# A change to a kernel

A Trainium2 kernel in Tile. Each change is traced through the code before it is run; then its result is given, and at the end why.

## The inputs

From the reference program:

~~~python
D_MODEL = 1024
BATCH = 1
SEQ = 2048
DEPTH = 1
GRID_W = 64
CTX_LEN = 256
D_LRU = 1024
LRU_HEADS = 16
LRU_HEAD_DIM = D_LRU // LRU_HEADS
CONV_WIDTH = 4
CONV_PAD = (2, 1)
LRU_C = 8.0
D_POOL = 512
POOL_WINDOWS = (2, 4, 8, 16)
POOL_GROUP = D_POOL // len(POOL_WINDOWS)
D_FF = 4 * D_MODEL
N_BRANCH = 2
D_IN = 2 * D_LRU + D_POOL + N_BRANCH * D_MODEL
IN_SPLITS = (D_LRU, 2 * D_LRU, 2 * D_LRU + D_POOL)
N_MOD = 6
EPS = 1e-6
kernel_name = "hybrid_rglru_pool_dit_block"
_drawn_inputs = setup_inputs
def setup_inputs(seed: int = 0) -> dict:
    key = jax.random.key(seed)
    ks = jax.random.split(key, 24)
    f32 = jnp.float32
    D, L_ = D_MODEL, DEPTH
    def nrm(k, shape, scale):
        return jax.random.normal(k, shape, f32) * scale
    u = jax.random.uniform(ks[15], (L_, 2, D_LRU), f32, minval=0.9, maxval=0.999)
    return {
        "x": nrm(ks[0], (BATCH, SEQ, D), 1.0),
        "c": nrm(ks[1], (BATCH, D), 1.0),
        "ctx": nrm(ks[2], (BATCH, CTX_LEN, D), 1.0),
        "c_ctx": nrm(ks[3], (D,), 1.0),
        "w_ada": nrm(ks[4], (L_, D, N_MOD * D), 0.5 * D ** -0.5),
        "b_ada": nrm(ks[5], (L_, N_MOD * D), 0.02),
        "norm1_g": 1.0 + nrm(ks[6], (L_, D), 0.05),
        "norm2_g": 1.0 + nrm(ks[7], (L_, D), 0.05),
        "w_in": nrm(ks[8], (L_, D, D_IN), D ** -0.5),
        "conv_w": nrm(ks[9], (L_, CONV_WIDTH, D_LRU), CONV_WIDTH ** -0.5),
        "conv_b": nrm(ks[10], (L_, D_LRU), 0.02),
        "lru_w_r": nrm(ks[11], (L_, 2, LRU_HEADS, LRU_HEAD_DIM, LRU_HEAD_DIM), LRU_HEAD_DIM ** -0.5),
        "lru_b_r": nrm(ks[12], (L_, 2, D_LRU), 0.02),
        "lru_w_i": nrm(ks[13], (L_, 2, LRU_HEADS, LRU_HEAD_DIM, LRU_HEAD_DIM), LRU_HEAD_DIM ** -0.5),
        "lru_b_i": nrm(ks[14], (L_, 2, D_LRU), 0.02),
        "lru_lambda": jnp.log(u) - jnp.log1p(-u),
        "w_lru_out": nrm(ks[16], (L_, D_LRU, D), D_LRU ** -0.5),
        "pool_w": nrm(ks[17], (L_, len(POOL_WINDOWS), POOL_GROUP, POOL_GROUP), POOL_GROUP ** -0.5),
        "pool_scale": 1.0 + nrm(ks[18], (L_, D_POOL), 0.1),
        "w_pool_out": nrm(ks[19], (L_, D_POOL, D), D_POOL ** -0.5),
        "w_o": nrm(ks[20], (L_, D, D), D ** -0.5),
        "mlp_w1": nrm(ks[21], (L_, D, D_FF), D ** -0.5),
        "mlp_w2": nrm(ks[22], (L_, D_FF, D), D_FF ** -0.5),
        "final_g": 1.0 + nrm(ks[23], (D,), 0.05),
    }
def setup_inputs(seed=0):
    import zlib
    import numpy as np
    out = dict(_drawn_inputs(seed))
    spreads = {}
    factors = {'ctx': 8.0,
     'c_ctx': 4.294,
     'norm1_g': 3.902,
     'conv_b': 5.538,
     'lru_b_r': 29.634,
     'lru_b_i': 24.97,
     'pool_scale': 3.932,
     'norm2_g': 8.0}
    for name, (base, spread) in spreads.items():
        noise = np.random.default_rng([zlib.crc32(name.encode()), seed]).standard_normal(out[name].shape)
        drawn = base * np.exp(spread * noise) if base else spread * noise
        out[name] = __import__('jax').numpy.asarray(drawn.astype(out[name].dtype))
    for name, factor in factors.items():
        out[name] = (out[name] * factor).astype(out[name].dtype)
    return out
~~~

## The kernel

This version passes the check below. Parts that the changes do not touch are left out, as marked.

~~~python
from contextlib import ExitStack
import concourse.bass as bass
import concourse.tile as tile
from concourse import mybir
from concourse._compat import with_exitstack
F32 = mybir.dt.float32
F16 = mybir.dt.float16
I32 = mybir.dt.int32
AF = mybir.ActivationFunctionType
OP = mybir.AluOpType
AX = mybir.AxisListType
PSUM = bass.MemoryType.PSUM
DRAM = bass.MemoryType.DRAM
ABSMAX = bass.bass_isa.ReduceOp.absmax
P = 128
D = 1024
KT = 8
NB = 4
BW = 512
T = 2048
TC = 256
CO = 2056
L = CO + TC
# ... lines 24 to 27 left out
VC = {}
# ... lines 29 to 34 left out
GW = (342, 342, 340)
GT = (0, 684, 1368)
GMAX = max(GW)
HB = 512
@with_exitstack
def block_kernel(ctx: ExitStack, tc: tile.TileContext, a):
    nc = tc.nc
    V, S, G, TE = nc.vector, nc.scalar, nc.gpsimd, nc.tensor
    def pool(name, bufs, **kw):
        return tc.tile_pool(name=name, bufs=bufs, **kw)
    ctx.enter_context(tc.manual_schedule(engines={mybir.EngineType.SP}))
    cp = ctx.enter_context(pool("const", 1))
    sm = ctx.enter_context(pool("small", 4))
# ... lines 48 to 53 stand in the diff
    def ptile():
        return psum.tile([P, BW], F32, name="mm")
    def mm3(ps, ws, xs):
        n = 3 * len(ws)
        c = 0
        for (wh, wl), (xh, xl) in zip(ws, xs):
# ... lines 60 to 62 left out
    def scale_of(m, k, up=14):
        with tc.high_priority(offset=PRIO):
            return scale_of_(m, k, up)
    def scale_of_(m, k, up):
        g = sm.tile([P, k], F32, name=f"sc_g{k}")
        G.partition_all_reduce(g, m, P, ABSMAX)
        e = sm.tile([P, k], I32, name=f"sc_e{k}")
        V.tensor_scalar(e, g.bitcast(I32), 0x7F800000, None, op0=OP.bitwise_and)
        inv = sm.tile([P, k], F32, name=f"sc_inv{k}", bufs=8 if k == 1 else 4)
# ... lines 72 to 75 left out
    def absmax(out, x):
        V.tensor_reduce(out, x, axis=AX.X, op=OP.max, apply_absolute_value=True)
    def split(hi, lo, x, s):
        S.activation(hi, x, AF.Copy, scale=s)
        V.scalar_tensor_tensor(lo, x, s, hi, op0=OP.mult, op1=OP.subtract)
    def mul_small(x, y, k, name):
        o = sm.tile([P, k], F32, name=name)
        V.tensor_scalar(o, x, y, None, op0=OP.mult)
        return o
    def prep(srcs, joint=False, w16=None):
        k = len(srcs)
        raws, m = [], sm.tile([P, k], F32, name=f"wm{k}")
        for i, src in enumerate(srcs):
# ... lines 89 to 93 left out
        if joint:
            mj = sm.tile([P, 1], F32, name="wmj")
            V.tensor_reduce(mj, m, axis=AX.X, op=OP.max)
            m = mj
        s, inv = scale_of(m, 1 if joint else k)
# ... lines 99 to 113 left out
    def vc(name):
        o, w = VC[name]
        return vec[:, o:o + w]
    def vcol(name, i):
        o, _ = VC[name]
        return vec[:, o + i:o + i + 1]
    sil = cp.tile([P, KT, 2], F32, name="sil")
    sg = cp.tile([P, 16], F32, name="sg")
# ... lines 122 to 131 left out
    V.tensor_scalar(sp_z, sp_e, 2.0, None, op0=OP.add)
    V.reciprocal(sp_z, sp_z)
    V.tensor_tensor(sp_z, sp_z, sp_e, op=OP.mult)
    sp_q = cp.tile([P, 16], F32, name="sp_q")
    V.tensor_tensor(sp_q, sp_z, sp_z, op=OP.mult)
    sp_h = cp.tile([P, 16], F32, name="sp_h")
    V.memset(sp_h, 2.0 / 21)
    for k in (19, 17, 15, 13, 11, 9, 7, 5, 3, 1):
        V.tensor_tensor(sp_h, sp_h, sp_q, op=OP.mult)
        V.tensor_scalar(sp_h, sp_h, 2.0 / k, None, op0=OP.add)
    V.tensor_tensor(sp_h, sp_h, sp_z, op=OP.mult)
    V.scalar_tensor_tensor(sp_h, nlam, 0.0, sp_h, op0=OP.max, op1=OP.add)
    nsp8 = cp.tile([P, 16], F32, name="nsp8")
    V.tensor_scalar(nsp8, sp_h, -8.0, None, op0=OP.mult)
    sp4 = cp.tile([P, 16], F32, name="sp4")
    V.tensor_scalar(sp4, sp_h, 4.0, None, op0=OP.mult)
    z_d = [dram.tile([P, T], F32, name=f"z{j}") for j in range(KT)]
    y_d = [dram.tile([P, T], F32, name=f"y{j}") for j in range(4)]
    s_d = [[dram.tile([P, T], F32, name=f"s{i}_{n}") for n in range(KT)] for i in range(2)]
# ... lines 151 to 162 stand in the diff
        out = []
        for h in range(2):
            t = slot([P, 4, w])
            nc.sync.dma_start(t, src[:, 4 * h:4 * h + 4, :])
            out.append(t)
        return out
    def rstd(total, w, rs):
        ps = psm.tile([P, BW], F32, name="sm")
        TE.matmul(ps[:, :w], ones, total, start=True, stop=True)
        S.activation(rs, ps[:, :w], AF.Sqrt, bias=eps, scale=1.0 / D)
        V.reciprocal(rs, rs)
        return rs
    def rstd_of(x, w, t_tile):
        acc = None
        for q in range(4):
# ... lines 178 to 181 left out
            else:
                acc = sq
# ... lines 184 to 201 left out
    def load_x(b):
        t = apool.tile([P, KT, BW], F32, name=f"A{b}")
        nc.sync.dma_start(t, a["xT"][b])
        xb.append(t)
    def norm_x(x, w, eng):
        t = slot([P, 4, BW])[:, :, :w]
        with tc.high_priority(offset=PRIO // 2):
# ... lines 209 to 213 left out
            rs = rstd(t[:, 0, :], w, t[:, 1, :])
# ... lines 215 to 222 left out
    fills = [(i, n) for i in range(2) for n in range(KT)]
    def fetch_fill(k):
        for f in fills[k:k + 1]:
            fetch(("f",) + f, a["w_gt"][8 * f[0] + f[1]])
# ... lines 227 to 251 left out
    def ada1_dve(wt, c):
        acc = slot([P, 512])
# ... lines 254 to 279 left out
    def affine(scale, shift, g, m, up=14):
        gm = cp.tile([P, KT], F32, name=f"gm{m}")
        V.scalar_tensor_tensor(gm, scale, 1.0, g, op0=OP.add, op1=OP.mult)
        bd = sm.tile([P, 2], F32, name="bd")
        absmax(bd[:, 0:1], gm)
        absmax(bd[:, 1:2], shift)
        V.scalar_tensor_tensor(bd[:, 0:1], bd[:, 0:1], 32.0, bd[:, 1:2], op0=OP.mult, op1=OP.add)
        s, inv = scale_of(bd[:, 0:1], 1, up)
        V.tensor_scalar(gm, gm, s, None, op0=OP.mult)
        sh = cp.tile([P, KT], F32, name=f"sh{m}")
        V.tensor_scalar(sh, shift, s, None, op0=OP.mult)
        iv = cp.tile([P, 1], F32, name=f"iv{m}")
        V.tensor_copy(iv, inv)
        return gm, sh, iv
# ... lines 294 to 298 left out
    def make_h1(b):
        x, rs, sc = xs.pop(b)
# ... lines 301 to 304 left out
    def small_weights(src):
# ... lines 306 to 310 left out
        s, inv = scale_of(m, 1)
# ... lines 312 to 314 left out
    def ada_piece(q):
        acc = slot([P, D])
# ... lines 317 to 327 left out
        ps = psm.tile([P, BW], F32, name="sm")
# ... lines 329 to 333 left out
    class Fill:
        def __init__(self, tile_of=None):
            self.id = fills.pop(0)
            (self.w,), inv = wq.pop(("f",) + self.id)
            self.iv = mul_small(inv, inv_h, 1, "ivf")
            self.t = slot([P, T]) if tile_of is None else tile_of([P, T])
# ... lines 340 to 343 left out
        def evac(self, ps, b):
            S.activation(self.t[:, b * BW:b * BW + BW], ps, AF.Sigmoid, scale=self.iv)
        def store(self):
            nc.scalar.dma_start(s_d[self.id[0]][self.id[1]], self.t)
    def fill(tile_of=None):
# ... lines 349 to 354 stand in the diff
            self.j = j
            (self.w,), invw = wq.pop(("u", j))
            self.iv = sm.tile([P, 2], F32, name="ivu")
            V.tensor_tensor(self.iv[:, 0:1], invw, inv_h, op=OP.mult)
            self.invw = invw
            self.up = up = slot([P, UPL])
            G.memset(up[:, 0:2], 0.0)
            G.memset(up[:, 2 + T:2 + CO], 0.0)
            G.memset(up[:, 2 + L:UPL], 0.0)
# ... lines 364 to 378 left out
        def conv(self):
# ... lines 380 to 385 left out
            um = sm.tile([P, 1], F32, name="um")
            absmax(um, uc)
            su, invu = scale_of(um, 1)
            self.u16 = slot([P, 2, L], F16)
            split(self.u16[:, 0], self.u16[:, 1], uc, su)
            self.ivg = mul_small(invg, invu, 1, "ivg")
        def gates(self, between=()):
            j, uc, u16, g16 = self.j, self.uc, self.u16, self.g16
            self.RI = []
            rest = list(between)
            c = 0
            for d in range(2):
                R, I = slot([P, L]), slot([P, L])
                for o, w in BLK:
                    for i, dst in ((0, R), (1, I)):
                        ps = ptile()
                        wi = (2 * d + i) * 128
                        mm3(ps[:, :w], [(g16[:, 0, wi:wi + 128], g16[:, 1, wi:wi + 128])],
                            [(u16[:, 0, o:o + w], u16[:, 1, o:o + w])])
# ... lines 405 to 410 stand in the diff
                self.RI.append((R, I))
            for f in rest:
                f()
        def scans(self):
            j, RI = self.j, self.RI
            self.h = []
            for d in range(2):
                R, I = RI[d]
                Tt, A = slot([P, L]), slot([P, L])
                S.activation(Tt, R, AF.Tanh, scale=sp4[:, 8 * d + j:8 * d + j + 1])
                S.activation(A, R, AF.Exp, scale=nsp8[:, 8 * d + j:8 * d + j + 1])
                S.activation(R, Tt, AF.Sqrt)
                V.scalar_tensor_tensor(Tt, A, 1.0, Tt, op0=OP.add, op1=OP.mult)
                G.tensor_scalar(A, Tt, -1.0, 1.0, op0=OP.mult, op1=OP.add)
                V.scalar_tensor_tensor(R, A, 1.0, R, op0=OP.add, op1=OP.mult)
# ... lines 426 to 434 left out
        def gate(self):
            j = self.j
            (w,), invw = wq.pop(("g", j))
            iv = mul_small(invw, inv_h, 1, "ivp")
# ... lines 439 to 514 left out
    def spare(shape):
        return hcp.tile(shape, F32, name="hc")
    last = Fill(spare)
    fetch(("g", KT - 1), a["w_gl"][KT - 1])
    cur.gates([lambda b=b: last.block(b) for b in range(NB)])
# ... lines 520 to 524 left out
    def pool_sums(pi):
        (w,), invw = wq.pop(("p", pi))
        iv = mul_small(invw, inv_h, 1, "ivp")
# ... lines 528 to 536 left out
        lo, hi = 0, L
        for s in range(pi + 1):
            n = slot([P, L])
            if s == 0:
                lo, hi = 1, L
                V.tensor_tensor(n[:, lo:hi], c[:, lo - 1:hi - 1], c[:, lo:hi], op=OP.add)
            else:
                hs = 1 << (s - 1)
                lo, hi = lo + hs, hi - hs
# ... lines 546 to 549 left out
        V.tensor_tensor(m, m, rows(pt), op=OP.subtract)
        mf = m.rearrange("p r c -> p (r c)")
        mx = sm.tile([P, 1], F32, name="um")
        absmax(mx, mf)
        s, inv = scale_of(mx, 1)
        m16 = slot([P, 2, T], F16)
        split(m16[:, 0], m16[:, 1], mf, s)
        ivy = mul_small(inv, invpw, 1, "ivy")
        return m16, mul_small(ivy, vcol("ps", pi), 1, "ivy2")
    def pool_mix(pi, m16, iv):
        y = slot([P, T])
        wi = pi * 128
        for b in range(NB):
            ps = ptile()
            sl = slice(b * BW, b * BW + BW)
            mm3(ps, [(pw16[:, 0, wi:wi + 128], pw16[:, 1, wi:wi + 128])], [(m16[:, 0, sl], m16[:, 1, sl])])
            S.activation(y[:, sl], ps, AF.Copy, scale=iv)
        absmax(ymax[:, pi:pi + 1], y)
        nc.scalar.dma_start(y_d[pi], y)
    fetch(("p", 2), a["w_p"][2])
    cur.gate()
    pend = {3: pool_sums(3)}
# ... lines 572 to 579 stand in the diff
    pool_mix(2, *pend[2])
    fill(spare)
    fetch_fill(0)
    pend[0] = pool_sums(0)
# ... lines 584 to 684 stand in the diff
            self.ev, self.done, self.ps = ev, done, {}
        def product(self, n):
            ao, bo, bank = PROD[n]
            if bank not in self.ps:
                self.ps[bank] = ptile()[:, :self.w]
                first = True
            else:
                first = False
            ps = self.ps[bank]
            for k in range(self.m):
                ah, al = self.aop(ao, k)
                bh, bl = self.bop(bo, k)
                for i, (l, r) in enumerate(((ah, bh), (ah, bl), (al, bh))):
                    TE.matmul(ps, l, r, start=(first and k == 0 and i == 0),
                              stop=(k == self.m - 1 and i == 2),
                              skip_group_check=(bank != "Y"))
            self.ev(n, ps)
    pend = [None]
    def run(job):
        prev = pend[0]
        for who, n in ((job, 1), (prev, 3), (prev, 7), (job, 5), (job, 2), (prev, 4), (job, 6)):
            if who is not None:
                who.product(n)
# ... lines 708 to 764 stand in the diff
        o = sm.tile([P, 1], F32, name=name, bufs=6)
        V.tensor_tensor(o, x, y, op=OP.mult)
        return o
    def values(out, iv, then):
        e = {}
        def ev(n, ps):
            if n in (1, 5, 6):
                e[n] = e_tile(ps.shape[-1])
                S.activation(e[n], ps, AF.Copy, scale=iv)
            elif n == 4:
                o = out(1, 0) if out else e_tile(ps.shape[-1])
                S.activation(o, ps, AF.Copy, scale=iv)
                then(1, 0, o)
            else:
                of, (r, c) = {2: (1, (0, 0)), 7: (5, (1, 1)), 3: (6, (0, 1))}[n]
                o = out(r, c) if out else e[of]
                V.scalar_tensor_tensor(o, ps, iv, e[of], op0=OP.mult, op1=OP.add)
                then(r, c, o)
        return ev
    def sums(acc, cs):
        def ev(n, ps):
            for r, c in {1: [(0, 0)], 2: [(0, 0)], 3: [(0, 1)], 4: [(1, 0)], 5: [(1, 1)], 6: [(0, 1)], 7: [(1, 1)]}[n]:
                o = acc(r, c)
                V.scalar_tensor_tensor(o, ps, cs(r), o, op0=OP.mult, op1=OP.add)
        return ev
    def inv_of(kind, i):
        b = BASE[kind] + i
        return inv_u[:, b:b + 1]
    class Stage:
        def __init__(self, g):
# ... lines 795 to 839 stand in the diff
            w = self.w
            m = sm.tile([P, 1], F32, name="um")
            V.tensor_reduce(m, self.mx[:, :, 0], axis=AX.X, op=OP.max)
            s, inv = scale_of(m, 1, UP)
            self.inv_m = sm.tile([P, 1], F32, name="ivm")
            V.tensor_copy(self.inv_m, inv)
            self.mc = []
            fs = []
            for k in range(4):
                k0, k1 = self.mt[k], self.mt[k + 4]
                if k % 2 == 0:
                    f = f_tile(w)
                t = f[:, 3 * (k % 2):3 * (k % 2) + 3, :]
                b12 = k0[:, 1, :]
                sub(V, t[:, 1, :], k1[:, 1, :], b12)
# ... lines 855 to 890 stand in the diff
            return
        for c in range(2):
            e = e_tile(w)
            S.activation(e, x[:, c, :], AF.Square)
            G.tensor_tensor(acc[:, c, :], acc[:, c, :], e, op=OP.add)
    def root(acc, w):
        for c in range(2):
            ps = psm.tile([P, BW], F32, name="sm")[:, :w]
# ... lines 899 to 919 stand in the diff
        w = GW[g]
        rs = xm_tile(w)
        nc.sync.dma_start(rs, rs_d[g])
        h2[g] = []
        for k in range(4):
            f = f_tile(w)
            for n, sl in ((k, slice(0, 4, 3)), (k + 4, slice(1, 3))):
                x = f[:, sl, :]
                nc.sync.dma_start(x, x1_d[g][:, n, :].rearrange("p (c t) -> p c t", c=2))
                V.scalar_tensor_tensor(x, x, aff2[0][:, n:n + 1], rs, op0=OP.mult, op1=OP.mult)
                S.activation(x, x, AF.Identity, bias=aff2[1][:, n:n + 1])
            t_sums(V, f[:, 0, :], f[:, 1, :], f[:, 2, :], f[:, 3, :], f)
            c = c_tile()
            for lo, hi in ((0, 4), (4, 7)):
# ... lines 934 to 939 stand in the diff
            t = xm_tile(GW[g])
            nc.sync.dma_start(t, x1_d[g][:, n, :].rearrange("p (c t) -> p c t", c=2))
            x1[g].append(t)
# ... lines 943 to 949 stand in the diff
            if "f" not in box:
                box["f"] = f_tile(w)
                fs.append(box["f"])
            return box["f"][:, {(0, 0): 0, (1, 0): 1, (1, 1): 2, (0, 1): 3}[r, c], :]
        def done():
            f = box["f"]
            S.activation(f[:, 0:4, :], f[:, 0:4, :], AF.Relu)
            S.activation(f[:, 0:4, :], f[:, 0:4, :], AF.Square, accum_out=ss[:, q % 2:q % 2 + 1])
# ... lines 958 to 964 stand in the diff
        def then():
            m = sm.tile([P, 1], F32, name="um")
            V.tensor_reduce(m, ss, axis=AX.X, op=OP.max)
            s, inv = scale_of(m, 1, UP)
# ... lines 969 to 992 stand in the diff
        box = {}
        def after(nq):
            if nq == 0:
                box["acc"] = xm_tile(w)
            for r in range(2):
                square_sum(box["acc"], x1[g][nq + 4 * r], w, nq == 0 and r == 0)
            if nq == 3:
                root(box["acc"], w)
                for n in range(KT):
                    x = x1[g][n]
# ... lines 1003 to 1012 stand in the diff
                load_x1(g)
# ... lines 1014 to 1020 stand in the diff
def _tiles(w, cols):
    k, n = w.shape[0] // P, cols[1] - cols[0]
    return w[:, cols[0]:cols[1]].reshape(k, P, n).transpose(1, 0, 2).reshape(P, k * n)
def layout(i):
    import numpy as np
# ... lines 1026 to 1032 left out
    o["vec"] = cat([col(g["c"][0]), col(g["c_ctx"]), col(g["b_ada"][0]), col(g["norm1_g"][0]), col(g["norm2_g"][0]),
                    col(g["final_g"]), col(g["conv_w"][0]), col(g["conv_b"][0]), col(g["lru_b_r"][0]),
                    col(g["lru_b_i"][0]), col(g["lru_lambda"][0]), col(g["pool_scale"][0])], axis=1)
# ... lines 1036 to 1043 left out
    cols = lambda w, o, n: np.stack([tl(w, o + 128 * i) for i in range(n)])
# ... lines 1045 to 1073 left out
~~~

## The check

Each version is built for the chip and then run in the instruction-level simulator with its race detector on. The run must end, and the outputs must be finite and agree with the reference within bounds. A version can fail by a data race, a semaphore race, a deadlock, NaN or inf, wrong values, a read of memory that it has not written, or a refusal by the build. The simulator fills memory that was never written with NaN and refuses most reads of bytes that still belong to an earlier tile. Tile gives a tile its slot at its first write; tiles of one tag take their slots in the order in which the code first writes them, while other ready work may be reordered; a deadlock over slots is found when the kernel is built.

## Change 1, to the kernel above

~~~diff
--- before.py
+++ after.py
@@ -48,6 +48,8 @@
     p1 = ExitStack()
     apool = p1.enter_context(pool("apool", 1))
     ring = p1.enter_context(pool("ring", 4))
+    hcp = p1.enter_context(pool("hcp", 1, reuse_waits="tile"))
+    prep1 = p1.enter_context(pool("prep1", 1, reuse_waits="tile"))
     psum = ctx.enter_context(pool("psum", 7, space=PSUM))
     psm = ctx.enter_context(pool("psmall", 1, space=PSUM))
     dram = ctx.enter_context(pool("dram", 1, space=DRAM))
@@ -151,12 +153,91 @@
     zmax = cp.tile([P, KT], F32, name="zmax")
     ymax = cp.tile([P, 4], F32, name="ymax")
     mod2 = cp.tile([P, 4, KT], F32, name="mod2")
+    UP = 12
+    inv_u = cp.tile([P, 44], F32, name="inv_u")
+    BASE = {"po": 0, "lo": 4, "wo": 8, "w1": 12, "w2": 28}
+    stash = {}
+    def sub(e, o, x, y):
+        e.tensor_tensor(o, x, y, op=OP.subtract)
+    def unit_sources(kind, i):
+        if kind == "w2":
+            p, h = i // 2, i % 2
+            out = []
+            for k in range(2):
+                for c in range(2):
+                    src = a["w2"][2 * (2 * p + k) + c].rearrange("p (r n) -> p r n", r=2)[:, :, h * 256:h * 256 + 256]
+                    cols = slice(k * 256, k * 256 + 256)
+                    if c == 0:
+                        out.append((slice(0, 4, 3), cols, src))
+                    else:
+                        out.append((slice(1, 3), cols, src))
+            return out
+        name, n0, n1 = {"po": ("w_po", i, i + 4), "lo": ("w_lo", i, i + 4), "wo": ("w_o", i, i + 4),
+                        "w1": ("w1", 2 * i, 2 * i + 1)}[kind]
+        wd = 256 if kind == "po" else HB
+        c = slice(0, wd)
+        src0 = a[name][n0].rearrange("p (s c) -> p s c", s=2)
+        src1 = a[name][n1].rearrange("p (s c) -> p s c", s=2)
+        return [(slice(0, 2), c, src0), (slice(3, 1, -1), c, src1)]
+    prep_order = [(k, i) for k in ("po", "lo", "wo") for i in range(4)]
+    for q in range(9):
+        if q < 8:
+            prep_order += [("w1", 2 * q), ("w1", 2 * q + 1)]
+        if q:
+            prep_order += [("w2", 2 * q - 2), ("w2", 2 * q - 1)]
+    prep_pool = [prep1, 1]
+    busy = [False]
+    def prepare():
+        for kind, i in prep_order:
+            wd = 256 if kind == "po" else HB
+            pp, nb = prep_pool
+            busy[0] = True
+            r = pp.tile([P, 4, HB], F32, name="praw")[:, :, :wd]
+            for sl, c, src in unit_sources(kind, i):
+                if sl.step == -1:
+                    for n, k in ((3, 0), (2, 1)):
+                        nc.sync.dma_start(r[:, n, c], src[:, k, :])
+                else:
+                    nc.sync.dma_start(r[:, sl, c], src)
+            yield
+            m = sm.tile([P, 2], F32, name="wm2")
+            junk = pp.tile([P, 2, 7, 128], F16, name="pout", bufs=nb)
+            for h in range(2):
+                S.activation(junk.rearrange("p h o c -> p (h o c)")[:, :2 * wd], r[:, 2 * h:2 * h + 2, :],
+                             AF.Abs, accum_out=m[:, h:h + 1])
+            mj = sm.tile([P, 1], F32, name="wmj")
+            V.tensor_reduce(mj, m, axis=AX.X, op=OP.max)
+            s, inv = scale_of(mj, 1, UP)
+            su = sm.tile([P, 1], F32, name="su")
+            V.tensor_copy(su, s)
+            V.tensor_copy(inv_u[:, BASE[kind] + i:BASE[kind] + i + 1], inv)
+            t = dram.tile([P, 2, 7, wd], F16, name=f"st_{kind}{i}")
+            yield
+            for c0 in range(0, wd, 128):
+                c = slice(c0, c0 + 128)
+                f = pp.tile([P, 3, 128], F32, name="psum", bufs=nb)
+                u = pp.tile([P, 2, 7, 128], F16, name="pout", bufs=nb)
+                sub(G, f[:, 1, :], r[:, 0, c], r[:, 3, c])
+                G.tensor_tensor(r[:, 3, c], r[:, 3, c], r[:, 2, c], op=OP.add)
+                sub(G, f[:, 0, :], r[:, 3, c], r[:, 0, c])
+                sub(G, f[:, 2, :], r[:, 1, c], f[:, 0, :])
+                for x, lo, hi in ((r[:, :, c], 0, 4), (f, 4, 7)):
+                    S.activation(u[:, 0, lo:hi, :], x, AF.Copy, scale=su)
+                    V.scalar_tensor_tensor(u[:, 1, lo:hi, :], x, su, u[:, 0, lo:hi, :], op0=OP.mult, op1=OP.subtract)
+                nc.scalar.dma_start(t[:, :, :, c], u)
+                if c0 + 128 == wd:
+                    stash[(kind, i)] = t
+                    busy[0] = False
+                yield
+    prep_steps = prepare()
+    def tick(n=1):
+        for _ in range(n):
+            next(prep_steps, None)
     st = ExitStack()
-    i1 = st.enter_context(pool("icnt", 1))
+    i1 = st.enter_context(pool("icnt", 1, side="right"))
     icnt = i1.tile([P, 5, 64], F32, name="icnt")
     nc.sync.dma_start(icnt, a["icnt"])
-    slots = st.enter_context(pool("slots", 10, reuse_waits="tile"))
-    hcp = st.enter_context(pool("hcp", 1, reuse_waits="tile"))
+    slots = st.enter_context(pool("slots", 10, reuse_waits="tile", side="right"))
     def slot(shape, dt=F32):
         return slots.tile(shape, dt, name="slot")
     def load_x(src, w, sizes=4):
@@ -349,6 +430,7 @@
         f = Fill(tile_of)
         for b in range(NB):
             f.block(b)
+            tick()
         f.store()
     class Lru:
         def __init__(self, j):
@@ -405,6 +487,7 @@
                         S.activation(dst[:, o:o + w], ps[:, :w], AF.Sigmoid,
                                      bias=vcol("br" if i == 0 else "bi", 8 * d + j), scale=self.ivg)
                     c += 1
+                    tick()
                     if c % 2 == 0 and rest:
                         rest.pop(0)()
                 G.tensor_tensor(I, I, uc, op=OP.mult)
@@ -572,8 +655,6 @@
     fetch_fill(0)
     fetch(("p", 1), a["w_p"][1])
     pend[2] = pool_sums(2)
-    fill(spare)
-    fetch_fill(0)
     fetch(("p", 0), a["w_p"][0])
     pool_mix(3, *pend[3])
     pend[1] = pool_sums(1)
@@ -584,101 +665,87 @@
     pool_mix(1, *pend[1])
     fill(spare)
     fetch_fill(0)
+    fetch_fill(1)
     pool_mix(0, *pend[0])
-    while fills:
-        fill(spare)
     st.close()
+    st = ExitStack()
+    cpl = st.enter_context(pool("C", 8, reuse_waits="tile", side="right"))
+    fpl = st.enter_context(pool("F", 2, reuse_waits="tile", side="right"))
+    def c_tile():
+        return cpl.tile([P, 2, 7, GMAX], F16, name="C")
+    def f_tile(w):
+        return fpl.tile([P, 7, GMAX], F32, name="F")[:, :, :w]
+    def t_sums(e, b11, b21, b22, b12, f):
+        sub(e, f[:, 5, :], b22, b12)
+        sub(e, f[:, 3, :], b12, b11)
+        sub(e, f[:, 4, :], b22, f[:, 3, :])
+        sub(e, f[:, 6, :], b21, f[:, 4, :])
+    def split_f(f, s, w, cuts=((0, 4), (4, 7))):
+        c = c_tile()
+        for lo, hi in cuts:
+            S.activation(c[:, 0, lo:hi, :w], f[:, lo:hi, :], AF.Copy, scale=s)
+            V.scalar_tensor_tensor(c[:, 1, lo:hi, :w], f[:, lo:hi, :], s, c[:, 0, lo:hi, :w],
+                                   op0=OP.mult, op1=OP.subtract)
+        return c
+    def joint_scale(maxes, n):
+        m = sm.tile([P, 1], F32, name="um")
+        absmax(m, maxes)
+        s, inv = scale_of(m, 1, UP)
+        ks = cp.tile([P, 2], F32, name=f"ivk{n}")
+        V.tensor_copy(ks[:, 0:1], s)
+        V.tensor_copy(ks[:, 1:2], inv)
+        return ks[:, 0:1], ks[:, 1:2]
+    def from_dram(srcs, half, g, s, k):
+        w, t0 = GW[g], GT[g]
+        f = f_tile(w)
+        for src, sl in ((srcs[k], slice(0, 4, 3)), (srcs[k + half], slice(1, 3))):
+            nc.sync.dma_start(f[:, sl, :], src[:, t0:t0 + 2 * w].rearrange("p (c t) -> p c t", c=2))
+        t_sums(G, f[:, 0, :], f[:, 1, :], f[:, 2, :], f[:, 3, :], f)
+        return split_f(f, s, w)
+    aff2 = affine(mod2[:, 2, :], mod2[:, 1, :], vc("g2"), 2, UP)
+    inv_h2 = aff2[2]
+    s_z, inv_z = joint_scale(zmax, KT)
+    s_y, inv_y = joint_scale(ymax, 4)
+    y_0 = [from_dram(y_d, 2, 0, s_y, k) for k in range(2)]
+    z_0 = [from_dram(z_d, 4, 0, s_z, k) for k in range(4)]
+    fill(spare)
+    fill(spare)
+    while busy[0]:
+        tick()
     p1.close()
-    st = ExitStack()
-    xmp = st.enter_context(pool("xm", 12, reuse_waits="tile"))
+    xmp = st.enter_context(pool("xm", 15, reuse_waits="tile"))
     wup = st.enter_context(pool("wu", 4, reuse_waits="tile"))
-    rawp = st.enter_context(pool("raw7", 2, reuse_waits="tile"))
-    cpl = st.enter_context(pool("C", 8, reuse_waits="tile"))
-    fpl = st.enter_context(pool("F", 2, reuse_waits="tile"))
     epl = st.enter_context(pool("E", 5, reuse_waits="tile"))
-    UP = 12
-    def sub(e, o, x, y):
-        e.tensor_tensor(o, x, y, op=OP.subtract)
+    prep_pool[:] = [st.enter_context(pool("prep2", 1, reuse_waits="tile")), 2]
     def xm_tile(w):
         return xmp.tile([P, 2, GMAX], F32, name="xm")[:, :, :w]
     def e_tile(w):
         return epl.tile([P, GMAX], F32, name="E")[:, :w]
-    inv_u = cp.tile([P, 40], F32, name="inv_u")
-    stash = {}
     units = {}
-    def unit_sources(kind, i):
-        if kind == "po":
-            return [(slice(0, 2), a["w_po"][i]), (slice(2, 4), a["w_po"][i + 4])]
-        if kind == "lo":
-            return [(slice(0, 2), a["w_lo"][i]), (slice(2, 4), a["w_lo"][i + 4])]
-        if kind == "wo":
-            return [(slice(0, 2), a["w_o"][i]), (slice(2, 4), a["w_o"][i + 4])]
-        if kind == "w1":
-            return [(slice(0, 2), a["w1"][2 * i]), (slice(2, 4), a["w1"][2 * i + 1])]
-        return [(slice(0, 4, 2), a["w2"][2 * i]), (slice(1, 4, 2), a["w2"][2 * i + 1])]
-    BASE = {"po": 0, "lo": 4, "wo": 8, "w1": 12, "w2": 28}
-    def prep_units(keys, keep):
-        wd = 256 if keys[0][0] == "po" else HB
-        m = sm.tile([P, 2], F32, name="wm2")[:, :len(keys)]
-        rs, us = [], []
-        for k, (kind, i) in enumerate(keys):
-            r = rawp.tile([P, 7, HB], F32, name="raw7")[:, :, :wd]
-            for sl, src in unit_sources(kind, i):
-                nc.sync.dma_start(r[:, sl, :], src.rearrange("p (s c) -> p s c", s=2))
-            rs.append(r)
-            u = wup.tile([P, 2, 7, HB], F16, name="wu")
-            units[(kind, i)] = u
-            us.append(u[:, :, :, :wd])
-        for k, (r, u) in enumerate(zip(rs, us)):
-            S.activation(u[:, 0, 0:4, :], r[:, 0:4, :], AF.Abs, accum_out=m[:, k:k + 1])
-            sub(G, r[:, 5, :], r[:, 0, :], r[:, 2, :])
-            G.tensor_tensor(r[:, 2, :], r[:, 2, :], r[:, 3, :], op=OP.add)
-            sub(G, r[:, 4, :], r[:, 2, :], r[:, 0, :])
-            sub(G, r[:, 6, :], r[:, 1, :], r[:, 4, :])
-        if len(keys) > 1:
-            mj = sm.tile([P, 1], F32, name="wmj")
-            V.tensor_reduce(mj, m, axis=AX.X, op=OP.max)
-            m = mj
-        s, inv = scale_of(m, 1, UP)
-        for (kind, i), r, u in zip(keys, rs, us):
-            b = BASE[kind] + (i // 2 if kind == "w2" else i)
-            if kind != "w2" or i % 2 == 0:
-                V.tensor_copy(inv_u[:, b:b + 1], inv)
-            for sl in (slice(0, 4), slice(4, 7)):
-                S.activation(u[:, 0, sl, :], r[:, sl, :], AF.Copy, scale=s)
-                V.scalar_tensor_tensor(u[:, 1, sl, :], r[:, sl, :], s, u[:, 0, sl, :], op0=OP.mult, op1=OP.subtract)
-            if keep:
-                t = dram.tile([P, 2, 7, wd], F16, name=f"st_{kind}{i}")
-                nc.scalar.dma_start(t, u)
-                stash[(kind, i)] = t
-    def load_units(keys):
-        for kind, i in keys:
+    order = []
+    for k, g in (("po", 0), ("lo", 0), ("po", 1), ("wo", 0), ("lo", 1), ("po", 2), ("wo", 1), ("lo", 2), ("w1", 0), ("wo", 2)):
+        order += [(g, (k, i)) for i in range(2 if k == "w1" else 4)]
+    for n in range(25):
+        g, q = n // 8, n % 8
+        if 0 < n < 24:
+            order += [(g, ("w1", 2 * q)), (g, ("w1", 2 * q + 1))]
+        if n:
+            g, q = (n - 1) // 8, (n - 1) % 8
+            order += [(g, ("w2", 2 * q)), (g, ("w2", 2 * q + 1))]
+    place = {k: n for n, k in enumerate(order)}
+    ahead = [0]
+    def ensure(g, key):
+        upto = min(place[(g, key)] + 2, len(order) - 1)
+        while ahead[0] <= upto:
+            kind, i = k = order[ahead[0]][1]
+            while k not in stash:
+                tick()
             wd = 256 if kind == "po" else HB
             u = wup.tile([P, 2, 7, HB], F16, name="wu")
-            nc.sync.dma_start(u[:, :, :, :wd], stash[(kind, i)])
-            units[(kind, i)] = u
-    order = []
-    for g in range(3):
-        order += [(g, [(k, i)]) for k in ("po", "lo", "wo") for i in range(4)]
-    for n in range(25):
-        g, q = n // 8, n % 8
-        if n < 24:
-            order += [(g, [("w1", 2 * q)]), (g, [("w1", 2 * q + 1)])]
-        if n:
-            g, q = (n - 1) // 8, (n - 1) % 8
-            order.append((g, [("w2", 2 * q), ("w2", 2 * q + 1)]))
-    place = {(g, k): n for n, (g, ks) in enumerate(order) for k in ks}
-    ahead = [0]
-    def ensure(g, key, more):
-        upto = min(place[(g, key)] + more, len(order) - 1)
-        while ahead[0] <= upto:
-            g_, ks = order[ahead[0]]
-            if g_ == 0:
-                prep_units(ks, True)
-            else:
-                load_units(ks)
+            nc.sync.dma_start(u[:, :, :, :wd], stash[k])
+            units[k] = u
             ahead[0] += 1
-    PROD = {1: (0, 0, "X"), 2: (1, 1, "Y"), 3: (6, 2, "Z"), 4: (3, 6, "X"), 5: (2, 3, "Z"), 6: (4, 4, "X"), 7: (5, 5, "X")}
+    PROD = {1: (0, 0, "X"), 2: (1, 1, "Y"), 3: (6, 2, "Z"), 4: (2, 6, "X"), 5: (3, 3, "Z"), 6: (4, 4, "X"), 7: (5, 5, "X")}
     class Job:
         def __init__(self, aop, bop, m, w, ev, done=None):
             self.aop, self.bop, self.m, self.w = aop, bop, m, w
@@ -708,57 +775,16 @@
                 if n == 4 and who.done:
                     who.done()
         pend[0] = job
-    def weights(keys, lo, wd):
-        us = [units[k] for k in keys]
+    def weights(key, first=0, step=128):
+        u = units[key]
         def aop(o, k):
-            if len(us) > 1:
-                u, c = us[k], lo
-            else:
-                u, c = us[0], lo + k * 128
+            c = first + k * step
             return u[:, 0, o, c:c + 128], u[:, 1, o, c:c + 128]
         return aop
     def acts(cs, w):
         def bop(o, k):
             return cs[k][:, 0, o, :w], cs[k][:, 1, o, :w]
         return bop
-    def c_tile():
-        return cpl.tile([P, 2, 7, GMAX], F16, name="C")
-    def f_tile(w):
-        return fpl.tile([P, 7, GMAX], F32, name="F")[:, :, :w]
-    def t_sums(e, b11, b21, b22, b12, f):
-        sub(e, f[:, 5, :], b22, b12)
-        sub(e, f[:, 3, :], b12, b11)
-        sub(e, f[:, 4, :], b22, f[:, 3, :])
-        sub(e, f[:, 6, :], b21, f[:, 4, :])
-    def split_f(f, s, w, cuts=((0, 4), (4, 7))):
-        c = c_tile()
-        for lo, hi in cuts:
-            S.activation(c[:, 0, lo:hi, :w], f[:, lo:hi, :], AF.Copy, scale=s)
-            V.scalar_tensor_tensor(c[:, 1, lo:hi, :w], f[:, lo:hi, :], s, c[:, 0, lo:hi, :w],
-                                   op0=OP.mult, op1=OP.subtract)
-        return c
-    def joint_scale(maxes, n):
-        m = sm.tile([P, 1], F32, name="um")
-        absmax(m, maxes)
-        s, inv = scale_of(m, 1, UP)
-        ks = cp.tile([P, 2], F32, name=f"ivk{n}")
-        V.tensor_copy(ks[:, 0:1], s)
-        V.tensor_copy(ks[:, 1:2], inv)
-        return ks[:, 0:1], ks[:, 1:2]
-    def from_dram(srcs, half, g, s):
-        w, t0 = GW[g], GT[g]
-        out = []
-        for k in range(half):
-            f = f_tile(w)
-            for src, sl in ((srcs[k], slice(0, 4, 3)), (srcs[k + half], slice(1, 3))):
-                nc.sync.dma_start(f[:, sl, :], src[:, t0:t0 + 2 * w].rearrange("p (c t) -> p c t", c=2))
-            t_sums(G, f[:, 0, :], f[:, 1, :], f[:, 2, :], f[:, 3, :], f)
-            out.append(split_f(f, s, w))
-        return out
-    aff2 = affine(mod2[:, 2, :], mod2[:, 1, :], vc("g2"), 2, UP)
-    inv_h2 = aff2[2]
-    s_y, inv_y = joint_scale(ymax, 4)
-    s_z, inv_z = joint_scale(zmax, KT)
     x1_d = [dram.tile([P, KT, 2 * GW[g]], F32, name=f"x1_{g}") for g in range(3)]
     rs_d = [dram.tile([P, 2, GW[g]], F32, name=f"rs_{g}") for g in range(3)]
     def small(x, y, name):
@@ -795,45 +821,43 @@
             self.g, self.w = g, GW[g]
             self.mt, self.x1 = {}, {}
             self.mx = sm.tile([P, KT, 2], F32, name="mx", bufs=2)
-        def load_y(self):
-            self.y = from_dram(y_d, 2, self.g, s_y)
-        def load_z(self):
-            self.z = from_dram(z_d, 4, self.g, s_z)
+            self.y, self.z = [], []
+        def load_y(self, k):
+            self.y.append(from_dram(y_d, 2, self.g, s_y, k))
+        def load_z(self, k):
+            self.z.append(from_dram(z_d, 4, self.g, s_z, k))
         def gates(self, which, n, t):
             t0 = GT[self.g]
             nc.sync.dma_start(t, s_d[which][n][:, t0:t0 + 2 * self.w].rearrange("p (c t) -> p c t", c=2))
-        def po(self):
-            for i in range(4):
-                ensure(self.g, ("po", i), 2)
-                for n in (i, i + 4):
-                    self.mt[n] = xm_tile(self.w)
-                    self.gates(1, n, self.mt[n])
-                def then(r, c, t, i=i):
-                    m = self.mt[i + 4 * r][:, c, :]
-                    G.tensor_tensor(m, m, t, op=OP.mult)
-                iv = small(inv_of("po", i), inv_y, "ivj")
-                run(Job(weights([("po", i)], 0, 256), acts(self.y, self.w), 2, self.w, values(None, iv, then)))
-        def lo(self):
-            for i in range(4):
-                ensure(self.g, ("lo", i), 2)
-                s = {}
+        def po(self, i):
+            ensure(self.g, ("po", i))
+            for n in (i, i + 4):
+                self.mt[n] = xm_tile(self.w)
+                self.gates(1, n, self.mt[n])
+            def then(r, c, t):
+                m = self.mt[i + 4 * r][:, c, :]
+                G.tensor_tensor(m, m, t, op=OP.mult)
+            iv = small(inv_of("po", i), inv_y, "ivj")
+            run(Job(weights(("po", i)), acts(self.y, self.w), 2, self.w, values(None, iv, then)))
+        def lo(self, i):
+            ensure(self.g, ("lo", i))
+            s = {}
+            for r in range(2):
+                s[r] = xm_tile(self.w)
+                self.gates(0, i + 4 * r, s[r])
+            def then(r, c, t):
+                m = self.mt[i + 4 * r][:, c, :]
+                G.tensor_tensor(t, t, s[r][:, c, :], op=OP.mult)
+                G.tensor_tensor(m, m, t, op=OP.add)
+            def done():
                 for r in range(2):
-                    s[r] = xm_tile(self.w)
-                    self.gates(0, i + 4 * r, s[r])
-                def then(r, c, t, s=s, i=i):
-                    m = self.mt[i + 4 * r][:, c, :]
-                    G.tensor_tensor(t, t, s[r][:, c, :], op=OP.mult)
-                    G.tensor_tensor(m, m, t, op=OP.add)
-                def done(i=i, s=s):
-                    for r in range(2):
-                        n = i + 4 * r
-                        junk = s[r]
-                        S.activation(junk, self.mt[n], AF.Abs, accum_out=self.mx[:, n, 0:1])
-                iv = small(inv_of("lo", i), inv_z, "ivj")
-                run(Job(weights([("lo", i)], 0, HB), acts(self.z, self.w), 4, self.w, values(None, iv, then), done=done))
-        def load_x(self):
+                    n = i + 4 * r
+                    S.activation(s[r], self.mt[n], AF.Abs, accum_out=self.mx[:, n, 0:1])
+            iv = small(inv_of("lo", i), inv_z, "ivj")
+            run(Job(weights(("lo", i)), acts(self.z, self.w), 4, self.w, values(None, iv, then), done=done))
+        def load_x(self, i):
             w, t0 = self.w, GT[self.g]
-            for n in (0, 4, 1, 5, 2, 6, 3, 7):
+            for n in (i, i + 4):
                 self.x1[n] = xm_tile(w)
                 nc.sync.dma_start(self.x1[n], a["xR"][:, n, t0:t0 + 2 * w].rearrange("p (c t) -> p c t", c=2))
         def merged(self):
@@ -855,36 +879,34 @@
                 sub(V, b12, b12, k0[:, 0, :])
                 sub(V, t[:, 0, :], k1[:, 1, :], b12)
                 sub(V, t[:, 2, :], k1[:, 0, :], t[:, 0, :])
-                fs.append(t)
-                self.mc.append(c_tile())
-            for part in range(4):
-                for k in range(4):
-                    c = self.mc[k]
-                    x, lo, hi = ((self.mt[k][:, 0:1, :], 0, 1), (self.mt[k][:, 1:2, :], 3, 4),
-                                 (self.mt[k + 4], 1, 3), (fs[k], 4, 7))[part]
-                    S.activation(c[:, 0, lo:hi, :w], x, AF.Copy, scale=s)
-                    V.scalar_tensor_tensor(c[:, 1, lo:hi, :w], x, s, c[:, 0, lo:hi, :w], op0=OP.mult, op1=OP.subtract)
-        def wo(self):
-            cs = sm.tile([P, 4, KT], F32, name="cso")
-            for i in range(4):
-                ensure(self.g, ("wo", i), 2)
-                iv = small(inv_of("wo", i), self.inv_m, "ivj")
-                V.tensor_scalar(cs[:, i, :], mod2[:, 0, :], iv, None, op0=OP.mult)
-                def acc(r, c, i=i):
-                    return self.x1[i + 4 * r][:, c, :]
-                def sc(r, i=i):
-                    return cs[:, i, i + 4 * r:i + 4 * r + 1]
-                def done(i=i):
-                    if i == 0:
-                        self.acc = xm_tile(self.w)
-                    for r in range(2):
-                        n = i + 4 * r
-                        nc.scalar.dma_start(x1_d[self.g][:, n, :], self.x1[n])
-                        square_sum(self.acc, self.x1[n], self.w, i == 0 and r == 0)
-                    if i == 3:
-                        root(self.acc, self.w)
-                        nc.scalar.dma_start(rs_d[self.g], self.acc)
-                run(Job(weights([("wo", i)], 0, HB), acts(self.mc, self.w), 4, self.w, sums(acc, sc), done=done))
+                c = c_tile()
+                self.mc.append(c)
+                for x, lo, hi in ((k0, 0, None), (k1, 1, 3), (t, 4, 7)):
+                    o = slice(0, 4, 3) if hi is None else slice(lo, hi)
+                    S.activation(c[:, 0, o, :w], x, AF.Copy, scale=s)
+                    V.scalar_tensor_tensor(c[:, 1, o, :w], x, s, c[:, 0, o, :w], op0=OP.mult, op1=OP.subtract)
+                yield
+        def wo(self, i):
+            if i == 0:
+                self.cs = sm.tile([P, 4, KT], F32, name="cso", bufs=2)
+            ensure(self.g, ("wo", i))
+            iv = small(inv_of("wo", i), self.inv_m, "ivj")
+            V.tensor_scalar(self.cs[:, i, :], mod2[:, 0, :], iv, None, op0=OP.mult)
+            def acc(r, c):
+                return self.x1[i + 4 * r][:, c, :]
+            def sc(r):
+                return self.cs[:, i, i + 4 * r:i + 4 * r + 1]
+            def done():
+                if i == 0:
+                    self.acc = xm_tile(self.w)
+                for r in range(2):
+                    n = i + 4 * r
+                    nc.scalar.dma_start(x1_d[self.g][:, n, :], self.x1[n])
+                    square_sum(self.acc, self.x1[n], self.w, i == 0 and r == 0)
+                if i == 3:
+                    root(self.acc, self.w)
+                    nc.scalar.dma_start(rs_d[self.g], self.acc)
+            run(Job(weights(("wo", i)), acts(self.mc, self.w), 4, self.w, sums(acc, sc), done=done))
     def square_sum(acc, x, w, first):
         if first:
             S.activation(acc, x, AF.Square)
@@ -899,21 +921,6 @@
             TE.matmul(ps, ones, acc[:, c, :], start=True, stop=True)
             S.activation(acc[:, c, :], ps, AF.Sqrt, bias=eps, scale=1.0 / D)
             V.reciprocal(acc[:, c, :], acc[:, c, :])
-    stages = [Stage(g) for g in range(3)]
-    stages[0].load_y()
-    stages[0].load_z()
-    for g in range(3):
-        sg = stages[g]
-        sg.po()
-        sg.lo()
-        sg.load_x()
-        run(None)
-        sg.merged()
-        if g < 2:
-            stages[g + 1].load_y()
-            stages[g + 1].load_z()
-        sg.wo()
-    run(None)
     h2 = {}
     x1 = {}
     def make_h2(g):
@@ -934,6 +941,7 @@
                 S.activation(c[:, 0, lo:hi, :w], f[:, lo:hi, :], AF.Copy)
                 sub(V, c[:, 1, lo:hi, :w], f[:, lo:hi, :], c[:, 0, lo:hi, :w])
             h2[g].append(c)
+            yield
     def load_x1(g):
         x1[g] = []
         for n in range(KT):
@@ -943,7 +951,7 @@
     hid = {}
     def m1_job(g, q, fs, ss, then):
         w = GW[g]
-        ensure(g, ("w1", q), 2)
+        ensure(g, ("w1", q))
         iv = small(inv_of("w1", q), inv_h2, "ivj")
         box = {}
         def out(r, c):
@@ -958,7 +966,7 @@
             t_sums(V, f[:, 0, :], f[:, 1, :], f[:, 2, :], f[:, 3, :], f)
             if then:
                 then()
-        return Job(weights([("w1", q)], 0, HB), acts(h2[g], w), 4, w, values(out, iv, lambda r, c, o: None), done=done)
+        return Job(weights(("w1", q)), acts(h2[g], w), 4, w, values(out, iv, lambda r, c, o: None), done=done)
     def m1(g, p):
         fs = []
         ss = sm.tile([P, 2], F32, name="ss")
@@ -969,24 +977,24 @@
             ih = sm.tile([P, 1], F32, name="ih")
             V.tensor_copy(ih, inv)
             hid[g, p] = [split_f(f, s, GW[g]) for f in fs], ih
-        run(m1_job(g, 2 * p, fs, ss, None))
-        run(m1_job(g, 2 * p + 1, fs, ss, then))
+        return [lambda: run(m1_job(g, 2 * p, fs, ss, None)), lambda: run(m1_job(g, 2 * p + 1, fs, ss, then))]
     def m2(g, p, after=None):
         w = GW[g]
-        cs = None
+        h = ih = cs = None
         for nq in range(4):
-            keys = [("w2", 2 * p), ("w2", 2 * p + 1)]
-            ensure(g, keys[0], 2)
+            key = ("w2", 2 * p + nq // 2)
+            ensure(g, key)
             if nq == 0:
                 h, ih = hid.pop((g, p))
-                iv = small(inv_of("w2", p), ih, "ivj")
+            if nq % 2 == 0:
+                iv = small(inv_of(*key), ih, "ivj")
                 cs = sm.tile([P, KT], F32, name="cs2")
                 V.tensor_scalar(cs, mod2[:, 3, :], iv, None, op0=OP.mult)
             def acc(r, c, nq=nq):
                 return x1[g][nq + 4 * r][:, c, :]
-            def sc(r, nq=nq):
+            def sc(r, nq=nq, cs=cs):
                 return cs[:, nq + 4 * r:nq + 4 * r + 1]
-            run(Job(weights(keys, nq * 128, HB), acts(h, w), 2, w, sums(acc, sc),
+            run(Job(weights(key, nq % 2 * 128, 256), acts(h, w), 2, w, sums(acc, sc),
                     done=(lambda nq=nq: after(nq)) if after else None))
     def finisher(g):
         w, t0 = GW[g], GT[g]
@@ -1003,10 +1011,45 @@
                     V.scalar_tensor_tensor(x, x, vcol("fg", n), box["acc"], op0=OP.mult, op1=OP.mult)
                     nc.scalar.dma_start(a["out"][:, n, t0:t0 + 2 * w].rearrange("p (c t) -> p c t", c=2), x)
         return after
-    make_h2(0)
+    def drain(it, n=1):
+        for _ in range(n):
+            next(it, None)
+    stages = [Stage(g) for g in range(3)]
+    stages[0].y, stages[0].z = y_0, z_0
+    for i in range(4):
+        stages[0].po(i)
+    for g in range(3):
+        sg = stages[g]
+        nx = stages[g + 1] if g < 2 else None
+        if g == 2:
+            h20 = make_h2(0)
+        for i in range(4):
+            sg.lo(i)
+            if nx and i < 2:
+                nx.load_y(i)
+            if g == 2:
+                drain(h20)
+            tick(2)
+        between = [lambda i=i: nx.po(i) for i in range(4)] if nx else m1(0, 0)
+        mg = sg.merged()
+        for n, f in enumerate(between):
+            f()
+            drain(mg, 1 if nx else 4)
+            if n == len(between) - 1:
+                sg.load_x(0)
+            tick(1)
+        for i in range(4):
+            if i < 3:
+                sg.load_x(i + 1)
+            sg.wo(i)
+            if nx:
+                nx.load_z(i)
+            tick(2)
     for g in range(3):
         for p in range(8):
-            m1(g, p)
+            if g or p:
+                for f in m1(g, p):
+                    f()
             if p == 0 and g:
                 m2(g - 1, 7, finisher(g - 1))
             if p == 1:
@@ -1014,7 +1057,9 @@
             if p:
                 m2(g, p - 1)
                 if p == 7 and g < 2:
-                    make_h2(g + 1)
+                    drain(make_h2(g + 1), 4)
+            if g == 0:
+                tick(4)
     m2(2, 7, finisher(2))
     run(None)
     st.close()
~~~

### Trace

1. The diff, hunk by hunk.
- Pools: `hcp` moves into `p1`; new `prep1` (bufs 1).
- `inv_u` grows to 44 columns. Generator `prepare` uses tags `praw`, `pout`, `psum` (SBUF) and `su`, and writes DRAM `st_*`. `icnt` and `slots` get `side="right"`.
- `tick()` is added in `fill` and `gates`.
- One `fill`/`fetch_fill` pair is removed; `fetch_fill(1)` is added.
- Pools `C`, `F` open before `p1.close()`, with `y_0`, `z_0` and two fills. `xm` goes 12 to 15, `raw7` is dropped, `prep2` is added. New `order`, `ensure`; `PROD` 4 and 5 swap operands.
- `weights(key, first, step)`; `Stage` methods work per `i`; `merged` and `make_h2` become generators.
- `m1` returns lambdas; `m2` uses new w2 units; the driver interleaves stages.

2. Operand order. Old w1: slots 0,1 = src0, slots 2,3 = src1 halves (S0,S1); `r5=r0-S0`, `r2=S0+S1`, PROD 4 read slot 3 (S1), PROD 5 slot 2 (sum). New: `(3, 0), (2, 1)` puts S0 in slot 3, S1 in slot 2; `f1=r0-r3`, `r3=r3+r2`, `f0=r3-r0`, `f2=r1-f0`. PROD `4: (2, 6)` reads S1, `5: (3, 3)` the sum. These match.
For w2, old unit j held `w2[2j]` in slots 0,2 and `w2[2j+1]` in 1,3. New: c=0 fills slots 0,3, c=1 fills 1,2, source index `2*(2p+k)+c`, columns `h*256`, placed at `k*256`. `weights(key, nq % 2 * 128, 256)` with h = nq//2 reads source column h*256+(nq%2)*128 = nq*128 of old unit 2p+k. Same values. `inv_u`: 28+15 = 43 < 44; `sc` binds `cs=cs`.

3. Abs pass. `junk` holds 2*7*128 = 1792 elements, 2*wd = 1024 are written. The accumulated sums of |r| per half bound every element; s-sums are at most twice the joint maximum, and UP=12 leaves fp16 headroom. `su` (4 bufs) is read only within its unit.

4. Steps per unit: 2 + wd/128, so po 4, others 6; 16 + 40*6 = 256 steps in total. Phase 1 ticks: 8 `gates` calls, 2 directions, one per BLK entry (BLK is left out; 5 pieces for L=2312 gives 80), plus 4 per `fill`. `while busy[0]` ends on a unit boundary, so no `prep1` tile crosses `p1.close()`; `pp, nb` is reread per unit. Later ticks: 3*16+16 = 64 fixed, minus 2 for g=2, and 32 more; `while k not in stash` forces any shortfall, so `stash[k]` is always written first.

5. Fills. Old: `fill; fetch_fill(0)` repeated, then a loop that could fill only the one fetched unit. The removed pair leaves two; `fetch_fill(0)`, `fetch_fill(1)` fetch both before the two `fill(spare)`. `apool`, `ring`, `hcp` live until `p1.close()`. Whether `Fill.block` or `prep` call `slot` after `st.close()` lies in lines left out; the old loop ran before the close. `inv` has 8 bufs for k=1: after the two fetches come pool_mix (none), `affine`, two `joint_scale`, and about two prepare units over 8 ticks: 7, and readers on VectorE need no later slot.

6. `wu` slots (4). `ensure` loads place+2. `run` finishes job n's products 3,7,4 inside `run(n+1)`. At `ensure(n+1)` units n, n+1, n+2 are live and n+3 takes the slot of n-1, finished in `run(n)`. Four suffice. Call order po0, lo0, po1, wo0, lo1, po2, wo1, lo2, w1(0,0..1), wo2 equals `order`. `units[k]` overwrite: equal keys are at least 8 places apart.

7. Does `merged` read `mx` before it is written? `run(None)` is gone. `lo(3)`'s `done` fires in the next `run`; `merged` is a generator whose body starts at `drain(mg, ...)` after `f()` of n=0, which is `nx.po(0)` or the first m1 job. All 8 columns are written by then. `load_y(0..1)` precedes `nx.po(0)`; `load_z(0..3)` precedes the next `lo(0)`. `make_h2(0)` reads `rs_d[0]`, written in `run(lo1(0))`, well earlier. `h2[0]` has 4 entries before m1.

8. `C` slots (8), g=0. y0 2 + z0 4 = 6. y0's last reader po0(3) ends in `run(lo0(0))`; y1 adds 2: 6 live. z0 is free after `run(po1(0))`; mc0..3 join y1: 6. During wo0, z1 adds 4 to mc 4; y1 frees in `run(wo0(0))`: 8. y2(0) after `run(lo1(0))`, which finished wo0(3): mc free. At g=2: z2 4 + h2 4 = 8; mc of g=1 freed in `run(lo2(0))`. After `run(m1 job0)` z2 is free, mc 4 joins h2 4: 8 of 8.

9. `C` at the hand-over to the MLP. m1 job1's `done` runs inside `run(wo2(0))` and calls `then`, whose `split_f` takes two more C tiles. Live: h2[0] (4, read by m1(0,1..7)) and mc (4, read by wo2(0..3)). The 9th tile waits until wo2(3)'s last product, which is issued in `run` of m1(0,1)'s first job. Is that a cycle? The remaining products of wo2(0..3) need only `x1`, `cs`, mc, `wu` and PSUM evacuated by VectorE `sums`; none needs `hid`. Tile may reorder ready ScalarE/VectorE work past the waiting split, so this continues into step 10.

10. What must run before mc frees: wo2(3) products 3,7,4. In `run(job)` with job = m1(0,1) job0, product 1 of the new job comes first, its `ev` writes an E tile only. `out` is called at n=2, allocating an `F` tile; both F slots hold `fs`, waiting on C. Order: (job,1),(prev,3),(prev,7),(job,5),(job,2),(prev,4). Product prev 4 is the last mc reader (slot 6 of all four tiles). Only the evacuation of job 2 needs F; its matmuls need a PSUM bank. Banks: job X, Z, Y plus prev X, Z = 5 of 7, and prev 4 reuses its X bank after the evacuation of prev 7, already issued. So prev 4 runs on TensorE, mc frees, the splits proceed, F frees. The cycle is open provided ScalarE and VectorE reorder; `manual_schedule` names only SP. The SP queue in fixed order carries `wu` loads waiting on jobs up to n-1, `load_x` and the `praw` loads of the ticks, none behind the split. `sm` tile held by the split: the `sc_s`-type scale; the ticks in the wo loop allocate more of this tag (4 bufs), at most two units in 8 ticks. Fits.

11. `xm` (15), g=0. During between: mt0 8, mt1 grows by 2 per po, mt0 frees 2 per drain: peak 8+2, s of lo0(3) 2 = 12; then mt1 8 + x1 pairs 2+2+2 + acc = 15 at worst, x1 pairs released after `done`. lo1: mt 8 + s 4 + last x1 2 + acc 1 = 15. At g=2 `rs` adds 1 after `run(lo2(0))` has freed x1 and acc; s 4+8+1 = 13.

12. Space, last phase, bytes per partition: xm 15*2736 = 41040, wu 57344, C 8*9600 = 76800, F 19200, E 6880, prep2 8192+7168+3072 = 18432; sum about 219,700 B = 214.5 KiB before constants. The passing version: 33024+57344+28672+76800+19200+6880 = 221,920 B. The new total with padding (xm 15*2752 = 41280) is 219,936, smaller by about 2 KB; `inv_u` and `su` add under 200 B. Phase 1 adds prep1 13,312 B; its total cannot be formed, nor the overlap of C+F (96,000 B) with apool, ring, hcp, though slots (10*9.3 KB) of similar size are freed first.

13. Weighing. No printed line gives a certain fault. The riskiest access is the ninth `C` tile at step 9, closed by `(prev, 4)` needing no F or C slot. Next come phase 1 space and slot waits on the ordered SP queue. Forecast: a pass, with a build-time deadlock the main alternative.

Verdict before the run: it passes the check (chance of passing: 50 in 100).

### Result

The version passed the check. It also gave the right result on a Trainium2 chip.

## Why change 1 passed

A near version was refused by the build:

~~~text
AssertionError: assertion failed: !self.released
  line 1110, in kernel: block_kernel(tc, aps)
  line 1027, in block_kernel: tick(2)
  line 232, in tick: next(prep_steps, None)
  line 216, in prepare: f = pp.tile([P, 3, 128], F32, name="psum", bufs=nb)
~~~

From that version to this one:

~~~diff
--- before.py
+++ after.py
@@ -187,8 +187,10 @@
             prep_order += [("w2", 2 * q - 2), ("w2", 2 * q - 1)]
     prep_pool = [prep1, 1]
+    busy = [False]
     def prepare():
         for kind, i in prep_order:
             wd = 256 if kind == "po" else HB
             pp, nb = prep_pool
+            busy[0] = True
             r = pp.tile([P, 4, HB], F32, name="praw")[:, :, :wd]
             for sl, c, src in unit_sources(kind, i):
@@ -226,4 +228,5 @@
                 if c0 + 128 == wd:
                     stash[(kind, i)] = t
+                    busy[0] = False
                 yield
     prep_steps = prepare()
@@ -708,4 +711,6 @@
     fill(spare)
     fill(spare)
+    while busy[0]:
+        tick()
     p1.close()
     xmp = st.enter_context(pool("xm", 15, reuse_waits="tile"))
@@ -1030,5 +1035,5 @@
         for n, f in enumerate(between):
             f()
-            drain(mg, 1 if nx else 2)
+            drain(mg, 1 if nx else 4)
             if n == len(between) - 1:
                 sg.load_x(0)
~~~

The weak place is the generator `prepare`, which spans `p1.close()`. It binds `pp, nb = prep_pool` once per unit, then allocates `junk`, `f` and `u` from `pp` over later steps: a po unit takes 4 steps in all, the others 6. `prep1` belongs to `p1`, so a unit begun before the close and resumed after it asks a closed pool for a tile.

The rule comes from the message: a released pool refuses `tile()` (`!self.released`). The near version stopped in the `tick(2)` that follows `sg.lo(i)`, at `f = pp.tile([P, 3, 128], F32, name="psum", bufs=nb)`. The message names no pool; `pp` is bound only to `prep1` or `prep2`, and `prep2` stays open until the last `st.close()`, so it is `prep1`.

This version sets `busy[0] = True` at the start of a unit, clears it beside `stash[(kind, i)] = t` in the last column piece, and runs `while busy[0]: tick()` before `p1.close()`. The next unit rebinds `pp` to `prep2`. The last hunk, `drain(mg, 1 if nx else 4)`, differs only at g=2 and touches no tile of `pp`. In the kernel before the change, `prep_units` prepared each unit in one call from pools that were open.

The other tight place is tag `C`: the `split_f` tiles in `then` wait with 8 of 8 slots live, and `(prev, 4)` frees the `mc` slots without needing a `C` or `F` slot.

The trace in hindsight. Step 4 decided it: `while busy[0]` ends on a unit boundary and `pp, nb` is reread. One count there is false: "3*16+16 = 64 fixed, minus 2 for g=2". Each g ticks 8+4+8 = 20, and g=2 two fewer, so 58; the further 32 stand, and `while k not in stash` makes the total immaterial. The 80 phase 1 ticks rested on a guessed BLK; step 5 (`slot` after `st.close()`) and step 10 (scale tags) rested on left-out lines. The build settles the open doubts: the ninth `C` tile, slot waits on the SP queue, and phase 1 space.

To carry over. When a generator that binds a pool for several steps and allocates tiles from it is stepped across that pool's close, check that a line drives it, before the close, to a point from which its next step rebinds its pool, whatever the number of steps taken so far.
